# A change to a kernel

A Trainium2 kernel in raw Bass. Each change is traced through the code before it is run; then its result is given, and at the end why.

## The inputs

From the reference program:

~~~python
D_MODEL = 1024
BATCH = 1
SEQ = 256
DEPTH = 2
N_MEM = 256
D_MIX = D_MODEL
CONV_HEADS = 4
CONV_DIM = D_MIX // 4
CONV_WIDTH = 3
REC_HEADS = 4
REC_DIM = D_MIX // 2
REC_HEAD_DIM = REC_DIM // REC_HEADS
REC_EXPAND = 128
REC_FDIM = REC_HEADS * REC_EXPAND
CHUNK = 64
POOL_DIM = D_MIX - CONV_DIM - REC_DIM
POOL_WINDOWS = (2, 4, 8, 16)
POOL_GROUP = POOL_DIM // len(POOL_WINDOWS)
D_IN = 3 * CONV_DIM + 2 * REC_FDIM + 2 * REC_DIM + POOL_DIM
CA_HEADS = 4
CA_HEAD_DIM = D_MODEL // CA_HEADS
D_FF = 2816
ALPHA = (2.0 * DEPTH) ** 0.25
BETA = (8.0 * DEPTH) ** -0.25
LN_EPS = 1e-5
RMS_EPS = 1e-6
GRID_W = 64
CTX_LEN = 256
N_MIXERS = 2
N_HEADS = 8
N_KV_HEADS = 2
HEAD_DIM = D_MODEL // N_HEADS
KV_REP = N_HEADS // N_KV_HEADS
QKV_DIM = (N_HEADS + 2 * N_KV_HEADS) * HEAD_DIM
Q_BLOCK = 128
WINDOW = 128
ROPE_THETA = 10000.0
NEG_INF = -1e30
N_WINDOW_LAYERS = DEPTH // N_MIXERS
PEER_HEADS = 8
PEER_TOPK = 16
N_KEYS = 128
N_EXPERTS = N_KEYS * N_KEYS
PEER_QDIM = 256
def setup_inputs(seed=0):
    out = dict(first_inputs(seed))
    for name, value in second_inputs(seed + 1).items():
        if name != "x":
            out[name + "_2"] = value
    return out
def setup_inputs(seed=0):
    import zlib
    import numpy as np
    out = dict(_drawn_inputs(seed))
    spreads = {}
    factors = {'rec_norm_g': 8.0,
     'pool_scale': 7.025,
     'norm1_gain_2': 8.0,
     'norm2_gain_2': 4.326,
     'q_norm_gain_2': 8.0,
     'k_norm_gain_2': 8.0,
     'attn_sinks_2': 8.0}
    for name, (base, spread) in spreads.items():
        noise = np.random.default_rng([zlib.crc32(name.encode()), seed]).standard_normal(out[name].shape)
        drawn = base * np.exp(spread * noise) if base else spread * noise
        out[name] = __import__('jax').numpy.asarray(drawn.astype(out[name].dtype))
    for name, factor in factors.items():
        out[name] = (out[name] * factor).astype(out[name].dtype)
    return out
~~~

## The kernel

This version passes the check below. Parts that the changes do not touch are left out, as marked.

~~~python
from contextlib import ExitStack, contextmanager
import numpy as np
import concourse.bass as bass
from concourse import mybir
F32 = mybir.dt.float32
BF16 = mybir.dt.bfloat16
U32 = mybir.dt.uint32
U8 = mybir.dt.uint8
ALU = mybir.AluOpType
ACT = mybir.ActivationFunctionType
AX = mybir.AxisListType.X
P = 128
D = 1024
KT = D // P
T = 256
NB = T // P
L = 2
# ... lines 18 to 24 left out
CA_SCALE = 256.0 ** -0.5
HEADS = 8
GROUPS = 2
# ... lines 28 to 31 left out
PEER_H = 8
TOPK = 16
SLOTS = PEER_H * TOPK
LOWEST = -3.0e38
NEG = -1e30
# ... lines 37 to 52 left out
DIAGS = 3
N_PAIRS = NB * SLOTS
PEER_PARTS = ((0, 0, 2, (0,) * 15),
              (0, 2, 4, (0,) * 15),
              (0, 4, 8, (0, 0, 0, 0, 2) + (2,) * 5 + (1, 2, 2, 2, 1)),
              (1, 0, 8, (7,) * 5 + (5,) * 5 + (3, 5, 5, 5, 2)))
# ... lines 59 to 64 stand in the diff
EARLY_DOTS = 8
LEVEL_DOTS = 3
SEARCH_DOTS = (0, 0, 2, 2, 2, 2, 4, 4, 4, 4, 4, 4, 6, 5, 5, 5, 5, 5, 5, 6, 7, 3)
MORE_EARLY = FF_SLOTS - sum(SEARCH_DOTS)
LATE_DOTS = SLOTS - FF_SLOTS - EARLY_DOTS - 8 * LEVEL_DOTS
MIX_SUMS = 8, 16, 16
assert sum(MIX_SUMS) + FF_SLOTS == SLOTS
CONSTS = dict(ident=128, mean_d=128, rot=128, cos=256, sin=256, rcount=512, restart=256,
              iota=16)
FIRST = dict(ln_g=32, ln_b=32, conv_w=6, lb=4, omlb=4, norm_g=4, pool_scale=2, pool_w=256)
SECOND = dict(ada_b=L * 48, gain1=L * 8, gain2=L * 8, q_gain=L, k_gain=L, sinks=8, c=16)
# ... lines 76 to 82 left out
class Lane:
    def __init__(self, eng, refills=()):
        self.eng, self.refills, self.loops, self.count = eng, refills, [], {}
    def begin(self, name):
        return 0 if name in self.refills else AHEAD.get(name, 0)
    def now(self, sem, back=0):
        v = self.count.setdefault(sem.name, self.begin(sem.name)) - back
        for reg, per in self.loops:
            if per.get(sem.name):
                v = reg * per[sem.name] + v
        return v
    def skip(self, sem, by):
        self.count[sem.name] = self.count.get(sem.name, self.begin(sem.name)) + by
    def next(self, sem, by=1):
        self.skip(sem, by)
        return self.now(sem)
    def adds(self, sem, by=1):
        self.skip(sem, by)
        return by
# ... lines 102 to 112 left out
def program(nc, a, out):
    with ExitStack() as ctx:
        def sems(names):
            return [ctx.enter_context(nc.semaphore(n)) for n in names.split()]
        (consts_in, window_in, vecs_in, masks_in, x_in, mem_in, ctx_in, subk_in) = sems(
            "consts_in window_in vecs_in masks_in x_in mem_in ctx_in subk_in")
        (chunk_done, gate_done, up_done, down_done) = sems(
            "chunk_done gate_done up_done down_done")
        (silu_done, hidden_done, resid_done, mean_done, centred_done, square_done, var_done, std_done,
         scaled_done, h_done) = sems(
            "silu_done hidden_done resid_done mean_done centred_done square_done var_done std_done "
            "scaled_done h_done")
        (layer_vecs, lb_max, lb_exp, eps_set, zeros_set) = sems(
            "layer_vecs lb_max lb_exp eps_set zeros_set")
        (z_done, f_done, log_done, decay_done, exp_done, qk_done, level_done, level_taken, o_done,
         o_square_done, o_ms_done, o_std_done) = sems(
            "z_done f_done log_done decay_done exp_done qk_done level_done level_taken o_done o_square_done "
            "o_ms_done o_std_done")
        (pooled_sums, pool_mm_done, pooled_done, conv_done, rec_done) = sems(
            "pooled_sums pool_mm_done pooled_done conv_done rec_done")
        (cs_done, cmax_done, cexp_done, cprob_done, cpt_done, cpt_taken, co_done, co_taken) = sems(
            "cs_done cmax_done cexp_done cprob_done cpt_done cpt_taken co_done co_taken")
        (c_silu, c_rows_in, c_rows_silu, ada_used, ada_taken, ada_done, mods_done) = sems(
            "c_silu c_rows_in c_rows_silu ada_used ada_taken ada_done mods_done")
        (sq2_done, ms2_done, std2_done, norm2_done, mod2_done) = sems(
            "sq2_done ms2_done std2_done norm2_done mod2_done")
        (qkv_taken, qk_sq_done, qk_ms_done, qk_std_done, rot_done, rot_taken, roped) = sems(
            "qkv_taken qk_sq_done qk_ms_done qk_std_done rot_done rot_taken roped")
        (s_done, s_max, sink_exp, s_exp, s_prob, pt_done, pt_taken, pv_done, pv_taken, x_added) = sems(
            "s_done s_max sink_exp s_exp s_prob pt_done pt_taken pv_done pv_taken x_added")
        (tm_done, tm_taken, pq_taken, sc_done, sc_taken, top_ready, top_exp, idx_done) = sems(
# ... lines 144 to 151 stand in the diff
            "pool_pause dve_pause dve_step stored")
        weights_in = sems(" ".join(f"weights_{s}" for s in range(WR)))
        rows_in = sems(" ".join(f"rows_{s}" for s in range(GR)))
        pairs_in = sems(" ".join(f"pairs_{s}" for s in range(PAIRS)))
        ff_in = [sems(f"{part}_in_0 {part}_in_1") for part in ("gate", "up", "down")]
        ada_in = sems(" ".join(f"ada_in_{s}" for s in range(GR)))
        ff_done = [gate_done, up_done, down_done]
        def sb(name, cols, dt=F32):
            return ctx.enter_context(nc.sbuf_tensor(name, [P, cols], dt))
# ... lines 161 to 167 left out
        x_t = view(sb("x_t", KT * T), 0, KT, T)
        mem_tile = sb("mem_t", KT * T)
        mem_t = view(mem_tile, 0, KT, T)
        window = view(mem_tile, 0, NB, T)
# ... lines 172 to 178 left out
        keys_t = view(sb("keys_t", GROUPS * 2 * T), 0, GROUPS, 2 * T)
# ... lines 180 to 192 left out
        gains = view(sb("gains", L * 2 * 8 * 2), 0, L, 2, 8, 2)
# ... lines 194 to 198 left out
        wts = sb("wts", SLOTS)
# ... lines 200 to 205 left out
        eps = sb("eps", 2)
        cond = sb("cond", 2 * KT)
        std = sb("std", T)
# ... lines 209 to 211 left out
        def const(name, *dims):
            at, n = cc[name]
            return view(consts, at, *(dims or (n,)))
# ... lines 215 to 220 stand in the diff
        resid = view(arena, 0, KT, T)
        mix = view(arena, 0, KT, T)
        sq = view(arena, 2048, KT, T)
        z_f, z_q, z_g = (view(arena, 2048 + 1024 * i, REC_H, T) for i in range(3))
        z_h, z_c, z_b = (view(arena, 5120 + 512 * i, 2, T) for i in range(3))
        v_tm = view(arena, 6656, NB, 2, T)
# ... lines 227 to 230 left out
        ca_pt = view(arena, 9728, NB, CA_H, P)
        qk = [[view(arena, 10752 + 2048 * i + 1024 * j, 4, T) for j in range(2)] for i in range(2)]
        ca_k = view(arena, 10752, KT, T)
        ca_v = view(arena, 12800, CA_H, NB, T)
# ... lines 235 to 243 left out
        sq2 = view(arena, 0, KT, T)
# ... lines 245 to 247 left out
        h2 = view(arena, 2048, KT, T)
# ... lines 249 to 272 left out
        ps_a = ctx.enter_context(nc.psum_tensor("ps_a", [P, 2048], F32))
        ps_b = ctx.enter_context(nc.psum_tensor("ps_b", [P, 1024], F32))
        ps_c = ctx.enter_context(nc.psum_tensor("ps_c", [P, 512], F32))
# ... lines 276 to 279 left out
        def _(eng):
            sp = Lane(eng, ("chunk_done", "gate_done", "up_done", "down_done"))
# ... lines 282 to 284 left out
            def chunk_loads(src, at, n):
                def load(s, row):
                    eng.wait_ge(chunk_done, sp.next(chunk_done))
                    eng.dma_start(wring[:, s, :], row).then_inc(weights_in[s], sp.adds(weights_in[s], 16))
# ... lines 289 to 297 left out
            def ff_loads(tile, ft, part):
                eng.wait_ge(ff_done[part], sp.next(ff_done[part]))
# ... lines 300 to 316 left out
            eng.dma_start(x_t, a["x_t"]).then_inc(x_in, 16)
# ... lines 318 to 350 left out
            chunk_loads(a["second_w"], LAYER_1 + ADA_CHUNKS + 8, 4)
            eng.wait_ge(chunk_done, sp.now(chunk_done))
# ... lines 353 to 361 stand in the diff
            G = nc.gpsimd
            def pause():
                eng.sem_inc(pool_pause, 1)
            def gather(table, where, at=0, n=SLOTS):
# ... lines 366 to 396 left out
            for done in ff_done:
                eng.wait_ge(done, po.next(done, L * 2 * FT))
            for l in range(L):
                for n in range(N_PAIRS):
# ... lines 401 to 404 left out
                    if l or n >= PAIRS:
                        eng.wait_ge(pair_used, po.next(pair_used))
# ... lines 407 to 412 left out
        def _(eng):
            pe = Lane(eng)
            mm = nc.tensor.matmul
# ... lines 416 to 443 left out
            def mean_of(src, bank, weights, ready, n_ready):
                for k in range(KT):
                    if k % (KT // n_ready) == 0:
                        eng.wait_ge(ready, pe.next(ready))
                    ins = mm(bank, weights, src[:, k, :], start=k == 0, stop=k == KT - 1)
                return ins
            def ada(n):
                per = {f"weights_{s}": 32 for s in range(WR)}
                with pe.loop(n // (2 * WR), chunk_done=2 * WR, ada_taken=2, ada_done=1, **per) as i:
# ... lines 453 to 459 left out
                    for half in range(2):
                        eng.wait_ge(ada_taken, pe.next(ada_taken))
                        for q in range(4):
                            ins = mm(ps_d[:, bass.ds(i * 16 + half * 8 + 2 * q, 2)], ada_row[half][0:2, q * P:(q + 1) * P],
                                     ident[0:2, 0:2], start=True, stop=True)
                    ins.then_inc(ada_done, pe.adds(ada_done))
            def mod_row_part(bank, s0, s1):
                for s in range(s0, s1):
                    w = chunk(s)
                    for k in range(2):
                        ins = mm(ps_b[0:2, bank * 512:(bank + 1) * 512], cond[:, 4 * s + 2 * k:4 * s + 2 * k + 2],
                                 w[:, k * 512:(k + 1) * 512], start=s + k == 0, stop=(s, k) == (WR - 1, 1))
                    ins.then_inc(chunk_done, pe.adds(chunk_done))
                if s1 == WR:
# ... lines 474 to 481 stand in the diff
                def stats(n, g):
                    eng.wait_ge(qk_sq_done, pe.next(qk_sq_done))
                    if n >= 2:
                        eng.wait_ge(qk_std_done, pe.next(qk_std_done))
                    mm(ps_a[:, (g % 2) * 512:(g % 2 + 1) * 512], mean_d, view(arena, 9216 + 512 * g, 512),
                       start=True, stop=True).then_inc(qk_ms_done, pe.adds(qk_ms_done))
                    eng.wait_ge(qkv_taken, pe.next(qkv_taken))
                    if rope:
                        if n >= 2:
                            eng.wait_ge(rot_taken, pe.next(rot_taken))
                        mm(ps_a[:, 1024 + (g % 2) * 512:1024 + (g % 2 + 1) * 512], rot, view(arena, 4096 + 512 * g, 512),
                           start=True, stop=True).then_inc(rot_done, pe.adds(rot_done))
                for n, g in enumerate(groups):
                    if g == 1:
                        mod_row_free()
                    fm_group(2 * g, ps_b[:, (g % 2) * 512:(g % 2 + 1) * 512], h2, None if n else mod_ready)
                    if n:
                        stats(n - 1, groups[n - 1])
                tm_group(2, ps_b[:, 512:1024], h2)
                stats(len(groups) - 1, groups[-1])
                eng.wait_ge(qkv_taken, pe.next(qkv_taken))
                pe.skip(qk_std_done, min(len(groups), 2))
                pe.skip(rot_taken, 2 if rope else 0)
            def attention(blocks, windowed):
                n, units = len(blocks) * P, NB * GROUPS
                eng.wait_ge(roped, pe.next(roped))
                def unit_scores(u):
                    b, g = u // GROUPS, u % GROUPS
                    if u:
                        eng.wait_ge(s_exp, pe.next(s_exp))
                    for r in range(REP):
# ... lines 513 to 520 stand in the diff
                unit_scores(0)
                for u in range(units):
                    if u + 1 < units:
                        unit_scores(u + 1)
                    eng.wait_ge(s_prob, pe.next(s_prob))
                    for j in blocks:
                        if u or j >= 2:
                            eng.wait_ge(pt_taken, pe.next(pt_taken))
                        for r in range(REP):
                            ins = mm((ps_c, ps_d)[j % 2][:, r * P:(r + 1) * P], probs[u % 2][:, r, j * P:(j + 1) * P],
# ... lines 531 to 545 left out
            def peer_scores(l, rows=False):
# ... lines 547 to 549 left out
                for k in range(KT):
                    eng.wait_ge(mod2_done, pe.next(mod2_done))
                for b in range(NB):
                    for g in range(PQ_CHUNKS // WR):
# ... lines 554 to 564 left out
                        for t in range(WR):
                            w = chunk(t)
                            for k in range(KT):
                                ins = mm(ps_b[:, (g % 2) * 512 + t * P:(g % 2) * 512 + (t + 1) * P],
                                         w[:, k * P:(k + 1) * P], h2[:, k, b * P:(b + 1) * P],
# ... lines 570 to 574 left out
                    for j in range(2 * PEER_H):
                        ins = mm(ps_a[:, j * N_KEYS:(j + 1) * N_KEYS], pq_t[:, j, b * P:(b + 1) * P],
                                 subk[:, l, j % 2, :], start=True, stop=True)
                    ins.then_inc(sc_done, pe.adds(sc_done))
                eng.wait_ge(sc_taken, pe.next(sc_taken))
            def weighted_sums(l):
# ... lines 581 to 586 stand in the diff
                    elif n == CTX_STATS:
                        eng.wait_ge(qk_sq_done, pe.next(qk_sq_done))
                        mm(ps_d[:, :], mean_d, view(arena, 9216 + 512 * 4, 512), start=True, stop=True).then_inc(
                            qk_ms_done, pe.adds(qk_ms_done))
                        eng.wait_ge(qkv_taken, pe.next(qkv_taken, 2))
                        pe.skip(qk_std_done, 1)
                for n in range(N_PAIRS):
                    b = n // SLOTS
                    if n % SLOTS == 0:
                        for j in range(2):
                            mm(ps_a[:, b * D + j * 512:b * D + (j + 1) * 512], zeros[:, 0:P], zeros[:, :], start=True,
                               stop=False, skip_group_check=True)
                    at = l * N_PAIRS + n
                    eng.wait_ge(diag_done, pe.next(diag_done))
                    for k in range(KT):
# ... lines 602 to 607 stand in the diff
            def finish():
                eng.wait_ge(pout_done, pe.next(pout_done, NB))
                for k in range(KT):
                    for b in range(NB):
                        ins = nc.tensor.transpose(acc_t[:, k, b * P:(b + 1) * P], h_tm[:, b, k * P:(k + 1) * P], ident)
# ... lines 613 to 620 left out
            rms()
# ... lines 622 to 633 left out
            def feed_forward(h_ready):
                for j in range(4):
                    mm(ps_a[:, j * 512:(j + 1) * 512], zeros[:, 0:P], zeros[:, :], start=True, stop=False,
                       skip_group_check=True)
# ... lines 638 to 666 left out
            def layer_norm():
                mean_of(resid, ps_c[:, 0:T], mean_d, resid_done, 4).then_inc(mean_done, pe.adds(mean_done))
                mod_row_part(1, 0, 1)
                mean_of(sq, ps_d[:, 0:T], mean_d, square_done, 4).then_inc(var_done, pe.adds(var_done))
# ... lines 671 to 676 left out
            for l in range(L):
# ... lines 678 to 690 left out
                def level(i):
# ... lines 692 to 695 left out
                    for b in range(NB if i < 8 else 1):
                        for h in range(REC_H):
                            ks = slice(b * P, (b + 1) * P)
# ... lines 699 to 749 left out
                for b in range(NB):
                    eng.wait_ge(cprob_done, pe.next(cprob_done))
                    for m in range(NB):
                        for h in range(CA_H):
                            ins = nc.tensor.transpose((ps_c, ps_d)[m][:, h * P:(h + 1) * P],
                                                      ca_e[b][:, h, m * P:(m + 1) * P], ident)
# ... lines 756 to 759 left out
                    for h in range(CA_H):
                        for c in range(2):
                            for m in range(NB):
                                ins = mm(ps_b[:, (2 * h + c) * P:(2 * h + c + 1) * P],
# ... lines 764 to 768 left out
                layer_norm()
                feed_forward(h_take)
# ... lines 771 to 777 stand in the diff
                    nc.tensor.transpose(ps_d[:, 0:2 * ADA_CHUNKS], mod_tm[0:2 * ADA_CHUNKS, :],
                                        ident[0:2 * ADA_CHUNKS, 0:2 * ADA_CHUNKS]).then_inc(ada_done, pe.adds(ada_done))
                    eng.wait_ge(x_final, pe.next(x_final, KT))
                qkv([0, 1, 2, 3, 4], True)
                eng.wait_ge(mods_done, 2 * L)
# ... lines 783 to 790 left out
        @block.scalar
        def _(eng):
# ... lines 793 to 819 stand in the diff
                    eng.wait_ge(mod_row_out[i % 2], ac.now(mod_row_out[i % 2]))
                if i >= CTX_MOD_ROWS:
# ... lines 822 to 827 left out
            def qkv(l, groups, first_block, deviations=True):
                def deviation(g):
                    eng.wait_ge(qk_ms_done, ac.next(qk_ms_done))
                    act(view(arena, 9216 + 512 * g, 512), ps_a[:, (g % 2) * 512:(g % 2 + 1) * 512], ACT.Sqrt,
                        scale=D / P, bias=eps[:, 1:2]).then_inc(qk_std_done, ac.adds(qk_std_done))
                for n, g in enumerate(groups):
# ... lines 834 to 836 left out
                    act(view(arena, 9216 + 512 * g, 512), bank, ACT.Square).then_inc(qk_sq_done, ac.adds(qk_sq_done))
                    act(view(arena, 4096 + 512 * g, 512), bank, ACT.Copy, scale=gain).then_inc(
# ... lines 839 to 846 left out
            def attention(blocks, sink):
                n, units = len(blocks) * P, NB * GROUPS
                def exps(u):
# ... lines 850 to 852 left out
                    for r in range(REP):
                        ins = act(probs[u % 2][:, r, 0:n], ps_a[:, r * 512:r * 512 + n], ACT.Exp, scale=SCALE,
                                  bias=stats[:, 4 + r:5 + r], accum_out=stats[:, 8 + r:9 + r])
                    ins.then_inc(s_exp, ac.adds(s_exp))
                exps(0)
                for u in range(units):
# ... lines 859 to 861 left out
                    for j in blocks:
                        eng.wait_ge(pt_done, ac.next(pt_done))
                        act(pt[:, j, :], (ps_c, ps_d)[j % 2][:, :], ACT.Copy).then_inc(pt_taken, ac.adds(pt_taken))
# ... lines 865 to 896 left out
            def weighted_sums(l):
                def gelus(n0, n1):
                    for n in range(n0, n1):
                        eng.wait_ge(dot_done, ac.next(dot_done))
                        act(wts[:, n % SLOTS:n % SLOTS + 1], dots[:, n % SLOTS:n % SLOTS + 1],
                            ACT.Gelu_apprx_tanh).then_inc(slot_gelu, ac.adds(slot_gelu))
                        if l == 0:
                            ctx_piece(n)
                def ctx_piece(n):
                    if n == CTX_RMS:
                        eng.wait_ge(x_final, ac.now(x_final))
                        squares(ctx_t)
                    elif n == CTX_STD:
                        deviation()
                    elif n == CTX_MOD:
# ... lines 912 to 917 stand in the diff
                            bias=eps[:, 1:2]).then_inc(qk_std_done, ac.adds(qk_std_done))
                at = 0
# ... lines 920 to 924 left out
                gelus(at, N_PAIRS)
# ... lines 926 to 968 left out
            def layer_norm(n):
                for j in range(4):
                    eng.wait_ge(centred_done, ac.next(centred_done))
                    act(
                        sq[:, 2 * j:2 * j + 2, :], resid[:, 2 * j:2 * j + 2, :], ACT.Square).then_inc(
                            square_done, ac.adds(square_done))
                eng.wait_ge(var_done, ac.next(var_done))
                act(std[:, :], ps_d[:, 0:T], ACT.Sqrt, bias=eps[:, 0:1]).then_inc(std_done, ac.adds(std_done))
                for k in range(KT):
                    if k % 2 == 0:
                        eng.wait_ge(scaled_done, ac.next(scaled_done))
                    act(x_t[:, k, :], resid[:, k, :], ACT.Identity, scale=vec(cur, fc, "ln_g", n * KT + k),
                                         bias=vec(cur, fc, "ln_b", n * KT + k)).then_inc(h_done, ac.adds(h_done))
            for l in range(L):
# ... lines 983 to 1017 left out
                for j in range(2):
                    act(view(arena, 8704 + 512 * j, 512), ps_a[:, 1024 + 512 * j:1536 + 512 * j],
                                                ACT.Square).then_inc(o_square_done, ac.adds(o_square_done))
                group(14, ca_v[:, 2])
                eng.wait_ge(o_ms_done, ac.next(o_ms_done))
                act(view(arena, 9728, 1024), ps_a[:, 0:1024], ACT.Sqrt, scale=D / P,
                                          bias=eps[:, 1:2]).then_inc(o_std_done, ac.adds(o_std_done))
# ... lines 1025 to 1037 left out
                for b in range(NB):
                    eng.wait_ge(cmax_done, ac.next(cmax_done))
                    for h in range(CA_H):
                        ins = act(ca_e[b][:, h, :], ps_a[:, b * 1024 + h * T:b * 1024 + (h + 1) * T], ACT.Exp,
                                  scale=CA_SCALE, bias=stats[:, 24 + 4 * b + h:25 + 4 * b + h],
                                  accum_out=stats[:, 32 + 4 * b + h:33 + 4 * b + h])
                    ins.then_inc(cexp_done, ac.adds(cexp_done))
                for b in range(NB):
                    if b:
                        eng.wait_ge(co_done, ac.now(co_done))
                    for m in range(NB):
                        eng.wait_ge(cpt_done, ac.next(cpt_done))
                        act(ca_pt[:, m, :, :], (ps_c, ps_d)[m][:, :], ACT.Copy).then_inc(cpt_taken, ac.adds(cpt_taken))
# ... lines 1051 to 1055 left out
                ac.skip(chunk_done, KT)
# ... lines 1057 to 1061 left out
            for l in range(L):
                if l == 0:
                    eng.wait_ge(h_done, ac.now(h_done))
                    rms(x_t, 0, 0, 0)
                    eng.wait_ge(mod_row_out[1], ac.now(mod_row_out[1]))
# ... lines 1067 to 1073 stand in the diff
                weighted_sums(l)
        @block.vector
        def _(eng):
            ve = Lane(eng, ("down_done",))
            V = nc.vector
            def bcast(ap, *shape):
                return ap.to_broadcast([P, *shape])
            def modulation(l, part, product):
                at = sc_["ada_b"][0] + ADA_CHUNKS * l + 24 * part
                V.tensor_tensor(mods[:, l, 24 * part:24 * part + 24], product, bcast(second[:, at:at + 24].unsqueeze(2), 24, 2),
# ... lines 1084 to 1086 left out
                V.scalar_tensor_tensor(gains[:, l, part], mods[:, l, 24 * part + 8:24 * part + 16, :], 1.0,
                                       bcast(second[:, at:at + 8].unsqueeze(2), 8, 2), ALU.add, ALU.mult).then_inc(
# ... lines 1089 to 1091 left out
            def ada_tiles(n):
                for j in range(tiles_done[0], min(tiles_done[0] + n, FIRST_ADA)):
# ... lines 1094 to 1098 left out
                        if c == 0:
                            ins.then_inc(dve_step, ve.adds(dve_step))
                    eng.wait_ge(dve_step, ve.now(dve_step))
# ... lines 1102 to 1114 stand in the diff
                    raw, r = qk_raw[:, 2 * g:2 * g + 2, :], qk_r[:, 2 * g:2 * g + 2, :]
                    out = qk_n[:, 2 * g:2 * g + 2, :] if g < 4 else keys_t[:, :, key_at:key_at + T]
                    eng.wait_ge(qkv_taken, ve.next(qkv_taken))
                    ada_tiles(tiles)
                    eng.wait_ge(qk_std_done, ve.next(qk_std_done))
                    V.reciprocal(r, r).then_inc(dve_step, ve.adds(dve_step))
                    if rope:
                        eng.wait_ge(rot_done, ve.next(rot_done))
                        V.tensor_tensor(raw, raw, bcast(cos.unsqueeze(1), 2, T), ALU.mult).then_inc(
                            dve_step, ve.adds(dve_step))
                        V.tensor_tensor(out, view(ps_a, 1024 + (g % 2) * 512, 2, T), bcast(sin.unsqueeze(1), 2, T),
# ... lines 1126 to 1136 left out
            def attention(blocks, windowed, tiles=0):
                n = len(blocks) * P
                for u in range(NB * GROUPS):
# ... lines 1140 to 1162 left out
                    V.reciprocal(stats[:, 20:24], stats[:, 8:12]).then_inc(dve_step, ve.adds(dve_step))
# ... lines 1164 to 1166 left out
                    V.tensor_tensor(over_sum[u % 2], bcast(ident.unsqueeze(1), REP, P),
                                    bcast(stats[:, 20:24].unsqueeze(2), REP, P), ALU.mult).then_inc(
                        s_prob, ve.adds(s_prob))
                ve.skip(pt_done, 2 * len(blocks))
            def gated_add(x, ps, l, part, who, added, ready=None):
                for k in range(KT):
                    if ready is not None and k % 2 == 0:
                        eng.wait_ge(ready, ve.next(ready, 2))
                    V.scalar_tensor_tensor(x[:, k, :], ps[:, k, :], mods[:, l, 24 * part + 16 + k, who:who + 1],
                                           x[:, k, :], ALU.mult, ALU.add).then_inc(added, ve.adds(added))
            def best_step(step, values, left, top, at):
                if step == 2:
                    return V.match_replace(left, top[:, 0:8], values, LOWEST)
                src, best = (values, slice(0, 8)) if step < 2 else (left, slice(8, 16))
# ... lines 1181 to 1196 left out
            def expert_ids(l, b, part, h0=0, h1=PEER_H, split=False):
# ... lines 1198 to 1202 left out
                if part == 0:
# ... lines 1204 to 1212 left out
                    for c in range(2):
                        V.tensor_copy(place[c][:, s0:s1], pos_u[:, (1 + c) * SLOTS + s0:(1 + c) * SLOTS + s1]).then_inc(
# ... lines 1215 to 1255 left out
            def gate_experts(b, h0=0, h1=PEER_H):
# ... lines 1257 to 1261 left out
                V.reciprocal(over, total).then_inc(dve_step, ve.adds(dve_step))
# ... lines 1263 to 1312 left out
                V.tensor_tensor(wts[:, :], wts[:, :], gate, ALU.mult).then_inc(dve_step, ve.adds(dve_step))
                eng.wait_ge(dve_step, ve.now(dve_step))
# ... lines 1315 to 1320 stand in the diff
                                               x_final, ve.adds(x_final))
            def weighted_sums(l):
                def dot(n):
                    at = l * N_PAIRS + n
                    arrived = pairs_in[at % PAIRS]
                    eng.wait_ge(arrived, ve.next(arrived, 16))
                    if at >= 2:
                        eng.wait_ge(dot_done, ve.now(dot_done, 1))
                    V.scalar_tensor_tensor(products[n % 2], pairs[:, at % PAIRS, 0, :], 1.0, h_tm[:, n // SLOTS, :],
                                           ALU.mult, ALU.mult, accum_out=dots[:, n % SLOTS:n % SLOTS + 1]).then_inc(
                                               dot_done, ve.adds(dot_done))
                def diag(n):
                    at, s = l * N_PAIRS + n, n % SLOTS
                    eng.wait_ge(slot_gelu, ve.next(slot_gelu))
                    if at >= DIAGS:
                        eng.wait_ge(pair_used, ve.next(pair_used))
                    V.tensor_scalar(diags[:, at % DIAGS, :], ident, wts[:, s:s + 1], gates[:, n // SLOTS, s:s + 1],
                                    ALU.mult, ALU.mult).then_inc(diag_done, ve.adds(diag_done))
# ... lines 1339 to 1346 stand in the diff
                            ve.skip(chunk_done, 4)
                            qk_norm([4], False, 0)
                        if n == ADD_FIRST:
                            eng.wait_ge(pair_used, ve.now(pair_used, -(DIAGS - (ADD_FIRST - SLOTS))))
                            gated_add_block(l, 0)
                at = 0
                for p, (b, h0, h1, after) in enumerate(PEER_PARTS):
# ... lines 1354 to 1372 left out
                        at += after[10 + part]
                    if p >= EARLY_PARTS:
# ... lines 1375 to 1382 stand in the diff
            eng.wait_ge(dve_step, ve.now(dve_step))
            V.memset(eps[:, 1:2], RMS_EPS).then_inc(eps_set, ve.adds(eps_set))
# ... lines 1385 to 1389 left out
            raw = [vec(first, fc, "lb", l * n_first, 4) for l in range(L)]
# ... lines 1391 to 1398 left out
            V.reciprocal(lbs[:, 20:24], lbs[:, 16:20]).then_inc(dve_step, ve.adds(dve_step))
# ... lines 1400 to 1501 left out
            def layer_norm(wait=0):
# ... lines 1503 to 1510 left out
                for j in range(4):
                    V.tensor_tensor(
                        resid[:, 2 * j:2 * j + 2, :], resid[:, 2 * j:2 * j + 2, :],
                        bcast(ps_c[:, 0:T].unsqueeze(1), 2, T), ALU.subtract).then_inc(
                            centred_done, ve.adds(centred_done))
                eng.wait_ge(std_done, ve.next(std_done))
                V.reciprocal(std[:, :], std[:, :]).then_inc(dve_step, ve.adds(dve_step))
                eng.wait_ge(dve_step, ve.now(dve_step))
                eng.wait_ge(centred_done, ve.now(centred_done))
                for j in range(4):
                    V.tensor_tensor(
                        resid[:, 2 * j:2 * j + 2, :], resid[:, 2 * j:2 * j + 2, :],
                        bcast(std[:, :].unsqueeze(1), 2, T), ALU.mult).then_inc(scaled_done, ve.adds(scaled_done))
            for l in range(L):
# ... lines 1525 to 1557 left out
                def decays(i):
                    if i == 8:
# ... lines 1560 to 1566 left out
                        V.tensor_tensor(
                            d[:, :, 0, :], bcast(both, *full), b[:, :, 0, :], ALU.subtract).then_inc(
                                dve_step, ve.adds(dve_step))
                        V.tensor_tensor(
                            d[:, :, 1, :], bcast(end[1], *full), b[:, :, 1, :], ALU.subtract).then_inc(
# ... lines 1572 to 1637 left out
                src, n = pool_u, 1
                for g, dst in enumerate((pool_s[0], pool_s[1], pool_s[0], pool_s[1])):
# ... lines 1640 to 1645 left out
                    src, n = dst, 2 * n
# ... lines 1647 to 1651 left out
                V.reciprocal(r, r).then_inc(dve_step, ve.adds(dve_step))
                eng.wait_ge(dve_step, ve.now(dve_step))
                V.tensor_tensor(dec[0], view(ps_a, 1024, REC_H, T), r, ALU.mult).then_inc(dve_step, ve.adds(dve_step))
# ... lines 1655 to 1673 left out
                for b in range(NB):
                    eng.wait_ge(cs_done, ve.next(cs_done))
                    mx, neg = stats[:, 48 + 4 * b:52 + 4 * b], stats[:, 24 + 4 * b:28 + 4 * b]
                    V.tensor_reduce(
                        mx, view(ps_a, b * 1024, CA_H, T), AX, ALU.max).then_inc(dve_step, ve.adds(dve_step))
                    eng.wait_ge(dve_step, ve.now(dve_step))
                    V.tensor_scalar(neg, mx, -CA_SCALE, None, ALU.mult).then_inc(cmax_done, ve.adds(cmax_done))
                for b in range(NB):
                    eng.wait_ge(cexp_done, ve.next(cexp_done))
                    rs = stats[:, 32 + 4 * b:36 + 4 * b]
                    V.reciprocal(stats[:, 48 + 4 * b:52 + 4 * b], rs).then_inc(dve_step, ve.adds(dve_step))
                    eng.wait_ge(dve_step, ve.now(dve_step))
                    V.tensor_tensor(
                        ca_e[b], ca_e[b], bcast(stats[:, 48 + 4 * b:52 + 4 * b].unsqueeze(2), CA_H, T),
# ... lines 1688 to 1690 left out
                ve.skip(chunk_done, WR)
                feed_forward(h_ctx, True)
                layer_norm()
                ve.skip(chunk_done, WR)
# ... lines 1695 to 1701 stand in the diff
                    eng.wait_ge(ada_done, ve.next(ada_done))
                    by_who = ps_d[:, 0:2 * ADA_CHUNKS].rearrange("p (w j) -> p j w", w=2)
                    for part in range(2):
                        modulation(1, part, by_who[:, 24 * part:24 * part + 24, :])
                ve.skip(chunk_done, QKV_CHUNKS)
                qk_norm(range(5), True, T)
                attention([0, 1, 2, 3], l == 1)
                project_out(x_t, l, 0)
                eng.wait_ge(x_added, ve.now(x_added))
                rms(x_t)
                ve.skip(chunk_done, NB * PQ_CHUNKS)
                weighted_sums(l)
                eng.wait_ge(x_final, ve.now(x_final))
def shape_constants():
# ... lines 1716 to 1734 left out
    window = np.where(np.abs(q - t[None, None, :]) <= 128, 0.0, NEG).astype(np.float32)
# ... lines 1736 to 1742 left out
def laid_out(x):
# ... lines 1744 to 1753 left out
    def act(v):
        return v.T.reshape(KT, P, T).transpose(1, 0, 2)
# ... lines 1756 to 1784 left out
    consts, masks, window = shape_constants()
    return dict(consts=consts, masks=masks, window=window, vecs1=np.concatenate(vecs1, 1),
                vecs2=np.concatenate([parts[n].reshape(P, -1) for n in SECOND], 1),
                x_t=act(x["x"][0]), mem_t=act(x["mem"][0]), ctx_t=act(x["ctx_2"][0]), ffn=np.concatenate(ffn),
# ... lines 1789 to 1807 left out
~~~

## The check

Each version is built for the chip and then run in the instruction-level simulator with its race detector on. The run must end, and the outputs must be finite and agree with the reference within bounds. A version can fail by a data race, a semaphore race, a deadlock, NaN or inf, wrong values, a read of memory that it has not written, or a refusal by the build. The simulator fills memory that was never written with NaN and refuses most reads of bytes that still belong to an earlier tile.

## Change 1, to the kernel above

~~~diff
--- before.py
+++ after.py
@@ -59,6 +59,7 @@
 EARLY_PARTS = 2
 CTX_RMS, CTX_MEAN, CTX_STD, CTX_NORM, CTX_MOD = (SLOTS + s for s in (12, 16, 20, 24, 26))
 CTX_QKV, CTX_TAKE, CTX_STATS, CTX_DEV, CTX_KEYS = (SLOTS + s for s in (30, 34, 38, 42, 46))
+X_RMS, X_MEAN, X_STD, X_NORM, X_MOD = (SLOTS + s for s in (56, 60, 64, 68, 72))
 ADD_FIRST = SLOTS + 6
 HEAD_SLOTS = GR
 FF_SLOTS = HEAD_SLOTS + TURN_SLOTS * FT_TURNS
@@ -144,8 +145,8 @@
             "tm_done tm_taken pq_taken sc_done sc_taken top_ready top_exp idx_done")
         (idx_now_done, row_used, dots_done, gelu_done, pout_done, po_tm_done, x_final) = sems(
             "idx_now_done row_used dots_done gelu_done pout_done po_tm_done x_final")
-        (pair_used, dot_done, slot_gelu, diag_done, block_done) = sems(
-            "pair_used dot_done slot_gelu diag_done block_done")
+        (pair_used, dot_done, slot_gelu, diag_done, tail_done) = sems(
+            "pair_used dot_done slot_gelu diag_done tail_done")
         (mod_row_taken, mod_tm_in) = sems("mod_row_taken mod_tm_in")
         mod_row_out = sems("mod_row_out_0 mod_row_out_1")
         (pool_pause, dve_pause, dve_step, stored) = sems(
@@ -215,6 +216,7 @@
         ident, mean_d, rot = const("ident"), const("mean_d"), const("rot")
         cos, sin, restart, iota = const("cos"), const("sin"), const("restart"), const("iota")
         rcount = const("rcount", 2, T)
+        ALL, FIRST_BLOCK, LAST_BLOCK = slice(0, T), slice(0, P), slice(P, T)
         def vec(tile, where, name, i=0, n=1):
             at = where[name][0] + i
             return tile[:, at:at + n]
@@ -353,9 +355,13 @@
             eng.dma_start(window, a["window"]).then_inc(window_in, 16)
             chunk_loads(a["second_w"], LAYER_1 + ADA_CHUNKS, SECOND_CHUNKS)
             chunk_loads(a["second_w"], LAYER_1 + ADA_CHUNKS + PQ_AT, PQ_CHUNKS)
-            eng.wait_ge(x_final, sp.next(x_final, KT + L * NB * KT))
-            eng.dma_start(out, x_t).then_inc(stored, 16)
-            eng.wait_ge(stored, 16)
+            eng.wait_ge(x_final, sp.next(x_final, KT + (L * NB - 1) * KT))
+            eng.dma_start(out[:, :, FIRST_BLOCK], x_t[:, :, FIRST_BLOCK]).then_inc(stored, 16)
+            for k in range(0, KT, KT // 2):
+                ks = slice(k, k + KT // 2)
+                eng.wait_ge(x_final, sp.next(x_final, KT // 2))
+                eng.dma_start(out[:, ks, LAST_BLOCK], x_t[:, ks, LAST_BLOCK]).then_inc(stored, 16)
+            eng.wait_ge(stored, 48)
         @block.gpsimd
         def _(eng):
             po = Lane(eng, ("row_used",))
@@ -474,8 +480,8 @@
                     pe.skip(mod_row_taken, 1)
             def mod_row_free():
                 eng.wait_ge(mod_row_taken, pe.now(mod_row_taken))
-            def rms():
-                mean_of(sq2, ps_c[:, 0:T], mean_d, sq2_done, 4).then_inc(ms2_done, pe.adds(ms2_done))
+            def rms(cols=ALL):
+                mean_of(sq2[:, :, cols], ps_c[:, cols], mean_d, sq2_done, 4).then_inc(ms2_done, pe.adds(ms2_done))
             def mod_ready(k):
                 eng.wait_ge(mod2_done, pe.next(mod2_done))
             def qkv(groups, rope):
@@ -513,8 +519,11 @@
                         q = qk_n[:, REP * g + r, b * P:(b + 1) * P]
                         if windowed:
                             mm(ps_a[:, r * 512:r * 512 + T], q, keys_t[:, g, 0:T], start=True, stop=True)
-                            mm(ps_a[:, r * 512 + T:r * 512 + 2 * T], q, keys_t[:, g, T:2 * T], start=True, stop=False)
-                            ins = mm(ps_a[:, r * 512 + T:r * 512 + 2 * T], ident, window[:, b, :], start=False, stop=True)
+                            mm(ps_a[:, r * 512 + T:r * 512 + 2 * T], q, keys_t[:, g, T:2 * T], start=True, stop=False,
+                               skip_group_check=True)
+                            far = (1 - b) * P
+                            ins = mm(ps_a[:, r * 512 + T + far:r * 512 + T + far + P], ident, window[:, b, far:far + P],
+                                     start=False, stop=True, skip_group_check=True)
                         else:
                             ins = mm(ps_a[:, r * 512:r * 512 + n], q, keys_t[:, g, 0:n], start=True, stop=True)
                     ins.then_inc(s_done, pe.adds(s_done))
@@ -581,6 +590,9 @@
                 def ctx_piece(n):
                     if n == CTX_MEAN:
                         rms()
+                    elif n == X_MEAN:
+                        rms(FIRST_BLOCK)
+                        pe.skip(mod2_done, KT)
                     elif n == CTX_QKV:
                         fm_group(8, ps_b[:, 0:512], h2, mod_ready)
                         tm_group(2, ps_b[:, 512:1024], h2)
@@ -602,6 +614,8 @@
                         ins = mm(ps_a[:, b * D + k * P:b * D + (k + 1) * P], pairs[:, at % PAIRS, 1, k * P:(k + 1) * P],
                                  diags[:, at % DIAGS, :], start=False, stop=n % SLOTS == SLOTS - 1,
                                  skip_group_check=True)
+                        if n == N_PAIRS - 1 and k % 2 and k < KT - 1:
+                            ins.then_inc(tail_done, pe.adds(tail_done))
                     ins.then_inc(pair_used, pe.adds(pair_used))
                     if l == 0:
                         ctx_piece(n)
@@ -771,7 +785,7 @@
                 layer_norm()
                 pe.skip(h_done, KT)
             for l in range(L):
-                rms()
+                rms(LAST_BLOCK if l else ALL)
                 if l == 0:
                     finish()
                     eng.wait_ge(mod_tm_in, 16)
@@ -793,27 +807,27 @@
             ac = Lane(eng)
             def act(out, in_, func, **k):
                 return nc.scalar.activation(out, in_, func, **k)
-            def squares(src, ready=None):
+            def squares(src, ready=None, cols=ALL):
                 for j in range(4):
                     if ready is not None:
                         eng.wait_ge(ready, ac.next(ready, 2))
                     act(
-                        sq2[:, 2 * j:2 * j + 2, :], src[:, 2 * j:2 * j + 2, :], ACT.Square).then_inc(
+                        sq2[:, 2 * j:2 * j + 2, cols], src[:, 2 * j:2 * j + 2, cols], ACT.Square).then_inc(
                             sq2_done, ac.adds(sq2_done))
-            def deviation():
+            def deviation(cols=ALL):
                 eng.wait_ge(ms2_done, ac.next(ms2_done))
-                act(std[:, :], ps_c[:, 0:T], ACT.Sqrt, bias=eps[:, 1:2]).then_inc(std2_done, ac.adds(std2_done))
-            def modulate(l, part, who):
+                act(std[:, cols], ps_c[:, cols], ACT.Sqrt, bias=eps[:, 1:2]).then_inc(std2_done, ac.adds(std2_done))
+            def modulate(l, part, who, cols=ALL):
                 for k in range(KT):
                     if k % 2 == 0:
                         eng.wait_ge(norm2_done, ac.next(norm2_done))
-                    act(h2[:, k, :], h2[:, k, :], ACT.Identity, scale=gains[:, l, part, k, who:who + 1],
+                    act(h2[:, k, cols], h2[:, k, cols], ACT.Identity, scale=gains[:, l, part, k, who:who + 1],
                                             bias=mods[:, l, 24 * part + k, who:who + 1]).then_inc(
                                                 mod2_done, ac.adds(mod2_done))
-            def rms(src, l, part, who, ready=None):
-                squares(src, ready)
-                deviation()
-                modulate(l, part, who)
+            def rms(src, l, part, who, ready=None, cols=ALL):
+                squares(src, ready, cols)
+                deviation(cols)
+                modulate(l, part, who, cols)
             def mod_row_take(i, bank, row):
                 eng.wait_ge(chunk_done, ac.next(chunk_done, WR))
                 if i >= 2:
@@ -912,6 +926,13 @@
                         modulate(1, 0, 1)
                     elif n == CTX_TAKE:
                         qkv(1, [4], 0, False)
+                    elif n == X_RMS:
+                        eng.wait_ge(x_final, ac.now(x_final, -KT))
+                        squares(x_t, cols=FIRST_BLOCK)
+                    elif n == X_STD:
+                        deviation(FIRST_BLOCK)
+                    elif n == X_MOD:
+                        modulate(1, 0, 0, FIRST_BLOCK)
                     elif n == CTX_DEV:
                         eng.wait_ge(qk_ms_done, ac.next(qk_ms_done))
                         act(view(arena, 9216 + 512 * 4, 512), ps_d[:, :], ACT.Sqrt, scale=D / P,
@@ -1067,7 +1088,7 @@
                     ac.skip(x_final, KT)
                 else:
                     ac.skip(x_final, KT)
-                    rms(x_t, l, 0, 0, x_final)
+                    rms(x_t, l, 0, 0, x_final, LAST_BLOCK)
                 qkv(l, range(5), 2)
                 attention([0, 1, 2, 3], l == 1)
                 peer_scores(x_t, l, 0, PEER_PARTS[:EARLY_PARTS])
@@ -1102,13 +1123,14 @@
                     ins.then_inc(ada_used, ve.adds(ada_used))
                     eng.wait_ge(ada_used, ve.now(ada_used))
                     tiles_done[0] += 1
-            def rms(src):
+            def rms(src, cols=ALL):
+                n = cols.stop - cols.start
                 eng.wait_ge(std2_done, ve.next(std2_done))
-                V.reciprocal(std[:, :], std[:, :]).then_inc(dve_step, ve.adds(dve_step))
+                V.reciprocal(std[:, cols], std[:, cols]).then_inc(dve_step, ve.adds(dve_step))
                 eng.wait_ge(dve_step, ve.now(dve_step))
                 for j in range(4):
-                    V.tensor_tensor(h2[:, 2 * j:2 * j + 2, :], src[:, 2 * j:2 * j + 2, :],
-                                                         bcast(std[:, :].unsqueeze(1), 2, T), ALU.mult).then_inc(
+                    V.tensor_tensor(h2[:, 2 * j:2 * j + 2, cols], src[:, 2 * j:2 * j + 2, cols],
+                                                         bcast(std[:, cols].unsqueeze(1), 2, n), ALU.mult).then_inc(
                                                              norm2_done, ve.adds(norm2_done))
             def qk_norm(groups, rope, key_at, tiles=0):
                 for g in groups:
@@ -1315,6 +1337,11 @@
             per_turn = dict(row_used=TURN_SLOTS, dve_step=1, **{f"rows_{s}": 16 * TURN_SLOTS // GR for s in range(GR)})
             def gated_add_block(l, b):
                 for k in range(KT):
+                    if b and k % 2 == 0:
+                        if k < KT - 2:
+                            eng.wait_ge(tail_done, ve.next(tail_done))
+                        else:
+                            eng.wait_ge(pair_used, ve.now(pair_used, -DIAGS))
                     tokens = x_t[:, k, b * P:(b + 1) * P]
                     V.scalar_tensor_tensor(tokens, ps_a[:, b * D + k * P:b * D + (k + 1) * P],
                                            mods[:, l, 40 + k, 0:1], tokens, ALU.mult, ALU.add).then_inc(
@@ -1339,8 +1366,12 @@
                 def slots(n0, n1):
                     for n in range(n0, n1):
                         dot(n)
-                        if n:
+                        if n and n < N_PAIRS - 1:
                             diag(n - 1)
+                        if n >= N_PAIRS - 2:
+                            diag(n)
+                        if l == 0 and n == X_NORM:
+                            rms(x_t, FIRST_BLOCK)
                         if l == 0 and n == CTX_NORM:
                             rms(ctx_t)
                         if l == 0 and n == CTX_KEYS:
@@ -1375,8 +1406,6 @@
                         gate_experts(b, h0, h1)
                         eng.wait_ge(dve_step, ve.now(dve_step))
                 slots(at, N_PAIRS)
-                diag(N_PAIRS - 1)
-                eng.wait_ge(pair_used, ve.now(pair_used, -DIAGS))
                 gated_add_block(l, 1)
             V.memset(zeros[:, :], 0.0).then_inc(zeros_set, ve.adds(zeros_set))
             V.memset(eps[:, 0:1], LN_EPS).then_inc(dve_step, ve.adds(dve_step))
@@ -1695,7 +1724,7 @@
                 ve.skip(h_done, 4 * KT)
             eng.wait_ge(h_done, ve.now(h_done))
             for l in range(L):
-                rms(x_t)
+                rms(x_t, LAST_BLOCK if l else ALL)
                 if l == 0:
                     eng.wait_ge(po_tm_done, ve.next(po_tm_done))
                     gated_add(ctx_t, acc_t, 0, 1, 1, x_final)
~~~

### Trace

1. Hunks in order.
- Constants: `X_RMS, X_MEAN, X_STD, X_NORM, X_MOD` = 184, 188, 192, 196, 200.
- Semaphores: `block_done` becomes `tail_done`.
- Column slices `ALL`, `FIRST_BLOCK` (0:128), `LAST_BLOCK` (128:256).
- Sync queue: one store of `x_t` becomes three, on `x_final` and `stored`.
- PE `rms(cols)`: `sq2`, `ps_c`.
- PE scores: window matmul narrowed to 128 columns, in banks r of `ps_a`.
- PE `ctx_piece`: `X_MEAN`, with a skip of `mod2_done`.
- PE tail: three increments of `tail_done` inside pair 255, columns of `ps_a`.
- PE layer start: only the last block when l = 1.
- ACT: `squares`, `deviation`, `modulate`, `rms` take columns; X pieces added; l = 1 uses `LAST_BLOCK`.
- DVE: `rms(cols)` on `std`, `h2`; `gated_add_block` waits inside; `slots` reorders the last diags and adds `X_NORM`; the final diag and full wait leave; l = 1 uses `LAST_BLOCK`.

2. Output counts. `x_final` receives 8 for context, then four blocks of 8, ending at 40. The first wait is 8 + (4-1)*8 = 32, exactly after layer 1 block 0. The next waits are 36 and 40. Block 1 writes columns 128:256, disjoint from the first store. The three stores give `stored` 48, and only the full 48 is waited for. Is an intermediate value misread? No: `eng.wait_ge(stored, 48)` is the only wait.

3. Window mask. For b = 0, `far` = 128; for b = 1, `far` = 0. Within the near block |q - t| is at most 127, so `np.abs(q - t[None, None, :]) <= 128` leaves zeros there. Omitting that addition preserves the scores. The keys matmul with `start=True` writes all 256 columns of T:2T and sets their bits, so the `start=False` add accumulates on the far 128. The near columns have no stop flag; the Trainium skill's PSUM page says stop has no observable effect, and both matmuls skip the group check. `ins.then_inc(s_done...)` is on a later matmul, and MATMULs complete in order. This closes.

4. Early RMS counts. Before `X_RMS`, ACT has `x_final` count 8, from its skip for the context. `ac.now(x_final, -KT)` is 16: context and layer 0 block 0. DVE issues that block after n = 134, before n = 184, so it can arrive. In layer 1 the skip makes 16 and `next(ready, 2)` gives 18, 20, 22, 24, the pairs of block 1.

5. Early RMS cycle. ACT squares after gelu 184; PE waits for `sq2_done` after pair 188; ACT waits for `ms2_done` after gelu 192; DVE waits for `std2_done` after dot 196; ACT modulates after gelu 200. DVE gives diag 188 after dot 189, so PE's piece needs nothing from DVE at 196. Dots up to 192 likewise precede DVE's wait. No cycle appears.

6. Early RMS memory. ACT overwrites `sq2` first block after its context `ms2_done` wait, so PE's context reads are finished. It rewrites `std` after the context modulation's four `norm2_done` waits, so DVE's reads are finished. Can DVE overwrite `h2` before the context qkv has read it? PE issues those matmuls at 158 and the mean at 188; the mean's completion reaches DVE through ACT's `std2_done`. PE completion order closes it. DVE's own read of `x_t` is ordered by ACT's wait on `x_final` 16 and then `std2_done`.

7. Layer 1 handoff. PE skips eight `mod2_done` values at `X_MEAN`, after `CTX_QKV` consumed the context's eight. The qkv waits then require both blocks' modulation of each k. `ps_c` columns 128:256 are written after ACT's `LAST_BLOCK` squares, which follow its `FIRST_BLOCK` deviation in strict FIFO. `std` and `h2` columns are disjoint. Gains for layer 1 part 0 are already used by `modulate(1, 0, 1)`. Every byte has a writer.

8. Last diags. At n = 253 comes diag 252. At 254, both `if` branches run: diag 253, diag 254. At 255 the first is false and the second gives diag 255. Each occurs once and in order. Diag 254 needs gelu 254, which needs dot 254, issued just before. No cycle.

9. Tail counts. On pair 255 PE increments `tail_done` at k = 1, 3, 5 and `pair_used` at k = 7. DVE waits at k = 0, 2, 4 for 1, 2, 3 in layer 0 and 4, 5, 6 in layer 1. At k = 6 its `pair_used` count is 253 in layer 0, and minus -3 gives 256; in layer 1, 509 gives 512. Counts match, and each awaited column's last accumulation is complete.

10. Tail banks. `ps_a` has 2048 fp32 columns, four banks of 512. Block 1 begins at `b * D` = 1024. The k columns are 128 wide: k = 0..3 occupy 1024:1536, bank 2, and k = 4..7 occupy bank 3. After k = 1, `tail_done` releases DVE to read 1024:1280 through `V.scalar_tensor_tensor(tokens, ps_a[:, b * D + k * P:...]`. PE continues with `mm(ps_a[:, b * D + k * P:...])` for k = 2 and 3 at 1280:1536, the same bank and the same 128 partitions. Is anything between them? PE has no wait inside the k loop, and DVE's next wait, for k = 2, follows its reads of k = 0 and 1. Nothing orders the pair.

11. The same happens after k = 5: DVE reads 1536:1792 of bank 3 once `tail_done` 3 arrives, while PE writes k = 6 and 7 at 1792:2048 of bank 3. Disjoint columns do not help: the Trainium skill's PSUM page says TensorE write against VectorE read in one bank and quadrant collides at disjoint columns too, and asks for guarding by bank.

12. Comparison of granularity. The existing `gated_add` waits every two k, but `acc_t` has 256 columns per k, so two k are a whole bank. In the tail, two k are half a bank. The old order waited for `pair_used` 256 or 512 before any read, covering both banks. The block 0 add at n = 134 waits for 128 while PE is in banks 2 and 3, so it stays apart. Semaphore delay might let k = 3 finish before DVE actually reads, but no line guarantees that.

13. Weighing. Output counts, mask, early RMS and last diags close. The riskiest new access is DVE's read of k = 0 and 1 against PE's write of k = 2 and 3, in layer 0 first. It is unordered bank sharing; whether it is reported depends on overlap or on bank-level tracking. The forecast is a PSUM bank conflict, with real uncertainty because the bytes themselves are disjoint.

Verdict before the run: it fails with a data race (chance of passing: 46 in 100).

### Result

The version failed with a data race.

~~~text
PsumBankConflict: PSUM bank conflict (core 0): DVE READ(ps_a) and the earlier PE WRITE(ps_a) both use PSUM bank 2, partitions 0-31, and nothing orders them: the earlier instruction is PE instruction #6985 and engine DVE is only synchronized with PE instructions through #6983.
Prior Instruction I-10336 :  PE Matmult out=[dt.float32@ps_a_set+1408:[[2048, 128], [1, 128]]] in=[dt.float32@arena_set+11904:[[19044, 128], [1, 128]], dt.float32@ring_set+7552:[[14336, 128], [1, 128]]] start_tensor_calc=False stop_tensor_calc=True tile_size=(128, 128) tile_position=(0, 0)  update:S[tail_done]++1
Current Instruction I-20254 : DVE TensorScalarPtr wait:S[tail_done]>=1 out=[dt.float32@x_t_set+128:[[2048, 128], [1, 128]]] in=[dt.float32@ps_a_set+1024:[[2048, 128], [1, 128]], dt.float32@mods_set+80:[[192, 128], [1, 1]], dt.float32@x_t_set+128:[[2048, 128], [1, 128]]] op0=AluOpType.mult reverse0=False op1=AluOpType.add reverse1=False apply_transpose=False is_tensor_scalar_addr=False is_scalar_tensor_tensor=True is_tensor_tensor_scan=False negate_second_output=False  update:S[x_final]++1
~~~

## Trying a fix

Steps 10 and 12 found it: DVE's k = 0 read at `ps_a_set+1024`, released by `tail_done>=1`, meets PE #6985, the k = 3 write at 1408, in bank 2; order reaches only #6983. Step 11 names bank 3's twin. One release per finished bank cures both.

~~~diff
--- before.py
+++ after.py
@@ -615,5 +615,5 @@
                                  diags[:, at % DIAGS, :], start=False, stop=n % SLOTS == SLOTS - 1,
                                  skip_group_check=True)
-                        if n == N_PAIRS - 1 and k % 2 and k < KT - 1:
+                        if n == N_PAIRS - 1 and k == KT // 2 - 1:
                             ins.then_inc(tail_done, pe.adds(tail_done))
                     ins.then_inc(pair_used, pe.adds(pair_used))
@@ -1338,6 +1338,6 @@
             def gated_add_block(l, b):
                 for k in range(KT):
-                    if b and k % 2 == 0:
-                        if k < KT - 2:
+                    if b and k % (KT // 2) == 0:
+                        if k == 0:
                             eng.wait_ge(tail_done, ve.next(tail_done))
                         else:
~~~

PE raises `tail_done` once per layer, after k = 3, its last write to bank 2; DVE waits for 1, then 2. The k = 4 wait for `pair_used` 256 or 512 follows the last write to bank 3. Both counts match. The remaining risk is layer 1, which the failed run never reached: the near window columns get no closing stop, and the split stores are untried. The chain of waits there looks sound, so a pass is likely. Chance of passing: 88 in 100.

The patched version passed the check.

The pass confirms that the conflict is gone and that the counts, the early RMS, the window mask and the split stores run together in the simulator; no hunk was tested alone, and the patched version was not run on a chip. The patch cures the fault. It gives up the releases after k = 1 and k = 5, and keeps DVE's work on bank 2 beside PE's on bank 3.

## Why change 1 failed

The rule is in the Trainium skill's PSUM page: guard two engines' accesses by bank and quadrant, not by address. Before the change, one `pair_used` wait for the whole last pair preceded every read of block 1. A chip would be harmed whenever the accesses overlap: the page measured TensorE write against VectorE read colliding even at disjoint columns.

The trace in hindsight. Steps 10 and 11 decided it: the two-k handoff of 256 columns was set against a 512-column bank, and no wait was found between PE's k = 1 and k = 3. The recounts hold: `x_final` 32, 36, 40; `pair_used` 256 and 512; and, in the failing version, `tail_done` 3 per layer. Step 12's remark that two k of `acc_t` fill exactly a bank rests on its base, which is left out. The result settles step 13's doubt whether disjoint bytes in one bank are reported. The bank 3 fault of step 11 was not reported by the failed run, which ended on bank 2, and is absent from the patched version, whose reads from k = 4 follow the last matmul. The pass also supports, in the simulator, the closures for the mask, early RMS and last diags.

To carry over. When a PSUM reader is released before the whole accumulation ends, convert the released columns to banks, and check that each of the writer's matmuls into that bank and the same quadrants is ordered before or after the read, not only those in the columns read.
